# A change to a kernel

A Trainium2 kernel in raw Bass. Each change is traced through the code before it is run; then its result is given, and at the end why.

## The inputs

From the reference program:

~~~python
D_MODEL = 1024
BATCH = 1
SEQ = 1024
DEPTH = 1
MIX_DIM = D_MODEL
RWKV_HEADS = 8
RWKV_HEAD_DIM = 64
RWKV_DIM = RWKV_HEADS * RWKV_HEAD_DIM
LORA_W = 64
LORA_A = 64
LORA_G = 128
DIFF_HEADS = 4
DIFF_HEAD_DIM = 64
DIFF_DIM = DIFF_HEADS * 2 * DIFF_HEAD_DIM
RWKV_COLS = 3 * RWKV_DIM + LORA_W + LORA_A + LORA_G
DIFF_COLS = 3 * DIFF_DIM
IN_COLS = RWKV_COLS + DIFF_COLS
Q_BLOCK = 128
D_FF = 2816
CONV_WIDTH = 3
DECAY_SCALE = math.exp(-0.5)
RWKV_LN_EPS = 64e-5
NORM_EPS = 1e-6
SUBLN_EPS = 1e-5
NEG_INF = -1e30
CHUNK = 64
HEAD_DIM = 64
H_FOX = 8
H_CHK = 8
W_FOX = H_FOX * HEAD_DIM
W_CHK = H_CHK * HEAD_DIM
LEFT_CHUNKS = 8
MAX_REL = 128
N_REL = 2 * MAX_REL + 1
N_BRANCH = 2
D_FF_2 = 4 * D_MODEL
EPS = 1e-6
NEG = -1e30
N_IN = 3 * W_FOX + H_FOX + 3 * W_CHK + N_BRANCH * D_MODEL
SPLITS = tuple(np.cumsum([W_FOX, W_FOX, W_FOX, H_FOX, W_CHK, W_CHK, W_CHK]).tolist())
_drawn_inputs = setup_inputs
def setup_inputs(seed=0):
    out = dict(first_inputs(seed))
    for name, value in second_inputs(seed + 1).items():
        if name != "x":
            out[name + "_2"] = value
    return out
def setup_inputs(seed=0):
    import zlib
    import numpy as np
    out = dict(_drawn_inputs(seed))
    spreads = {}
    factors = {'k_k': 8.0,
     'ln_x_b': 5.452,
     'lambda_q1': 8.0,
     'conv_b': 3.24,
     'norm1_2': 8.0,
     'rel_bias_2': 3.632,
     'norm2_2': 4.076,
     'final_norm_2': 2.673}
    for name, (base, spread) in spreads.items():
        noise = np.random.default_rng([zlib.crc32(name.encode()), seed]).standard_normal(out[name].shape)
        drawn = base * np.exp(spread * noise) if base else spread * noise
        out[name] = __import__('jax').numpy.asarray(drawn.astype(out[name].dtype))
    for name, factor in factors.items():
        out[name] = (out[name] * factor).astype(out[name].dtype)
    return out
~~~

## The kernel

This version passes the check below. Parts that the changes do not touch are left out, as marked.

~~~python
import math
from contextlib import ExitStack
import numpy as np
import concourse.bass as bass
from concourse import mybir
F32 = mybir.dt.float32
F32R = mybir.dt.float32r
ALU = mybir.AluOpType
ACT = mybir.ActivationFunctionType
AX_X = mybir.AxisListType.X
P = 128
T = 1024
D = 1024
KT = D // P
TT = T // P
HALF = 512
# ... lines 17 to 21 left out
FF_TILES = D_FF // P
FF2_TILES = 4096 // P
IN_TILES = 26
# ... lines 25 to 36 left out
N_REL = 2 * P + 1
REL = BAND + P - 1
# ... lines 39 to 52 left out
U_IN = 0
U_OUT = U_IN + IN_TILES
U_UP = U_OUT + KT
U_FA = U_UP + 2 * FF_TILES
U_QKV2 = U_FA + 1
U_BRANCH = U_QKV2 + 40
U_OUT2 = U_BRANCH + KT
U_UP2 = U_OUT2 + KT
# ... lines 61 to 63 left out
CHUNK = 64
class Steps:
    def __init__(self, sem, names):
        self.sem, self.names, self.at = sem, names, 0
# ... lines 68 to 82 left out
def build_program(nc, a, out):
    ctx = ExitStack()
    with ctx:
        base = 16512
        KB = 1024
        def at(name, offset_kb, shape, dt=F32):
            return nc.alloc_sbuf_tensor_at(name, shape, dt, offset=base + int(offset_kb * KB))
        def sem(name):
            return ctx.enter_context(nc.semaphore(name))
        def dram(name, shape):
            return nc.dram_tensor(name, shape, F32, kind="Internal").ap()
        xh = at("xh", 0, [P, KT, T], F32R)
        xl = at("xl", 32, [P, KT, T], F32R)
        wh = at("wh", 64, [P, 2, KT, P], F32R)
        wl = at("wl", 72, [P, 2, KT, P], F32R)
# ... lines 98 to 110 stand in the diff
        unshifted = [at("unshifted0", 120, [P, T]), at("unshifted1", 140, [P, T])]
        stage = at("stage", 153, [P, 2, T])
# ... lines 113 to 118 left out
        hres = at("hres", 148, [P, 2, T])
        draw = at("draw", 104, [P, 2, D])
        dh = at("dh", 88, [P, 2, D], F32R)
        dl = at("dl", 96, [P, 2, D], F32R)
        dh_last = at("dh_last", 0, [P, 2, D], F32R)
        dl_last = at("dl_last", 8, [P, 2, D], F32R)
# ... lines 125 to 140 left out
        ps = ctx.enter_context(nc.psum_tensor("ps", [P, 8, HALF], F32))
        def bank2(slot):
            return ps[:, 2 * slot:2 * slot + 2, :]
# ... lines 144 to 235 left out
        lam_dots = at("lam_dots", 201.5, [1, 4])
# ... lines 237 to 242 left out
        src_stored = [sem(f"src_stored{s}") for s in range(2)]
        x_hi = sem("x_hi")
# ... lines 245 to 252 stand in the diff
        w_lo = sem("w_lo")
        mm_done = sem("mm_done")
        evac_done = sem("evac_done")
# ... lines 256 to 260 left out
        def col(name, i, n=1):
            return cols[:, COL[name] + i:COL[name] + i + n]
        def col_at(name, i):
            return cols[:, bass.ds(COL[name] + i, 1)]
        def w_cols(w, col0, rows=D):
            return w[0:rows, bass.ds(col0, P)].rearrange("(k p) c -> p k c", p=P)
        def load_w(sp, n, s, source, first=False):
            if not first:
                sp.wait_ge(w_lo, n - 1)
            sp.dma_start(wraw[:, s, :, :], source).then_inc(w_loaded[s], 16)
        def split_hi(act, n, s, first=False):
            act.wait_ge(w_loaded[s], 8 * (n - s) + 16)
            if not first:
                act.wait_ge(mm_done, n - 1)
            nc.scalar.activation(wh[:, s, :, :], wraw[:, s, :, :], ACT.Copy).then_inc(w_hi, 1)
        def split_lo(pool, n, s, first=False):
            pool.wait_ge(w_hi, n + 1)
            nc.gpsimd.tensor_tensor(wl[:, s, :, :], wraw[:, s, :, :], wh[:, s, :, :].bitcast(F32),
                                    ALU.subtract).then_inc(w_lo, 1)
        def unit_products(pe, n, s, ready=None, first=False, x=None, before=None):
            hi, lo = x or (xh, xl)
            pe.wait_ge(w_lo, n + 1)
            if not first:
                pe.wait_ge(evac_done, n - 1)
            for kt in range(KT):
                if before is not None:
                    before(kt)
                if ready is not None:
                    pe.wait_ge(x_lo, ready + kt + 1)
                mm = three_products(2 * s, wh[:, s, kt, :], wl[:, s, kt, :], hi[:, kt, :], lo[:, kt, :],
                                    kt == 0, kt == KT - 1)
            mm.then_inc(mm_done, 1)
        def three_products(bank, w_hi_, w_lo_, x_hi_, x_lo_, start, stop):
            for w, x, k in ((w_hi_, x_hi_, 0), (w_hi_, x_lo_, 1), (w_lo_, x_hi_, 2)):
                for h in range(2):
                    mm = nc.tensor.matmul(ps[:, bank + h, :], w, x[:, h * HALF:(h + 1) * HALF],
                                          start=start and k == 0, stop=stop and k == 2)
            return mm
        def square_act(act, q, tile):
# ... lines 300 to 313 stand in the diff
                if q:
                    dve.wait_ge(stat_root, q // KT)
                nc.vector.tensor_copy(ss[:, :], sq[:, q % 2, :]).then_inc(ss_done, 1)
            else:
                dve.wait_ge(ss_done, q)
                nc.vector.tensor_tensor(ss[:, :], ss[:, :], sq[:, q % 2, :], ALU.add).then_inc(ss_done, 1)
        def prep_act(act, r, q, gain, ready):
            kt, s = r % KT, r % 2
            act.wait_ge(ready[0], ready[1])
            nc.scalar.activation(xh[:, kt, :], src[:, s, :], ACT.Identity, scale=col(gain, kt)).then_inc(x_hi, 1)
            square_act(act, q, src[:, s, :])
        def prep_dve(dve, r, q, gain, sums=False):
            kt, s = r % KT, r % 2
            dve.wait_ge(x_hi, r + 1)
            nc.vector.scalar_tensor_tensor(out=xl[:, kt, :], in0=src[:, s, :], scalar=col(gain, kt),
                                           in1=xh[:, kt, :].bitcast(F32), op0=ALU.mult, op1=ALU.subtract)\
                .then_inc(x_lo, 1)
            if sums:
# ... lines 332 to 351 stand in the diff
        rkv_ready = sem("rkv_ready")
        gate_w_ready = sem("gate_w_ready")
        masks = sem("masks")
        lora_act = sem("lora_act")
        rk_heads_ready = sem("rk_heads_ready")
        NBLK = TT
# ... lines 358 to 360 left out
        ROWS = [slice(0, CHUNK), slice(CHUNK, P)]
# ... lines 362 to 364 left out
        pre_root = Steps(sem("pre_root"), ["ksq", "r0", "r1"])
# ... lines 366 to 400 left out
        def prepare_pe(pe, j, what):
            mm = nc.tensor.matmul
            if what == "lora0" or what == "lora1":
                h = int(what[-1])
                half = slice(h * HALF, (h + 1) * HALF)
# ... lines 406 to 439 left out
        def scores_pe(pe, j, first=False):
# ... lines 441 to 471 left out
        def level_pe(pe, j, l, what):
# ... lines 473 to 489 left out
            for b in range(NBLK):
                for hh in range(2):
                    for r in range(2):
                        of = 1 - r if crossed(l - 1, hh) else r
# ... lines 494 to 529 left out
        def out_first(pe, tiles):
            n = U_OUT
            for kt in tiles:
# ... lines 533 to 538 left out
                mm = three_products(0, wh[:, n % 2, kt, :], wl[:, n % 2, kt, :], xh[:, kt, :], xl[:, kt, :], kt == 0, kt == 3)
# ... lines 540 to 683 left out
        def prepare_act(act, j, what):
            if what[:4] == "lora":
                h = int(what[-1])
                half = slice(h * HALF, (h + 1) * HALF)
# ... lines 688 to 741 left out
        def ln_act(act, j):
            for h in range(2):
                out_pe.wait(act, f"tY{h}", j)
                out_act.done(fn_act(y_mix[:, h * HALF:(h + 1) * HALF], ps[:, out_bank(j) + 4 * h, :], ACT.Identity,
                                    bias=col("ln_x_b", j), scale=col("ln_x_w", j)), f"ln{h}")
# ... lines 747 to 870 left out
        def level_dve(dve, j, l):
            for hh in range(2):
# ... lines 873 to 877 left out
                add = ps[:, 4 * hh, :].rearrange("p (b c) -> p b c", b=NBLK)
# ... lines 879 to 1016 left out
        lam_dve = sem("lam_dve")
        lam_act = sem("lam_act")
        lam_pe = sem("lam_pe")
# ... lines 1020 to 1116 left out
        def d1_program_pe(pe):
            mm = nc.tensor.matmul
# ... lines 1119 to 1230 left out
        def d1_program_act(act):
# ... lines 1232 to 1245 left out
            def scale(b, n):
# ... lines 1247 to 1254 left out
            def root(b):
# ... lines 1256 to 1317 left out
        def d1_program_dve(dve):
# ... lines 1319 to 1377 left out
            def shift(count=None):
                for u in shifts[:count]:
# ... lines 1380 to 1385 left out
                    else:
                        of = unshifted[u - 12]
# ... lines 1388 to 1497 left out
        PAIRS, FOX_PAIRS = 8, 4
# ... lines 1499 to 1502 left out
        def bias_part(b, n):
            size = P * len(keys_of(b, n))
            first = P * (4 - n) if b >= FOX_PAIRS and n < 4 else 0
# ... lines 1506 to 1538 left out
        TURN_BANK = turn_banks()
# ... lines 1540 to 1590 left out
        QKV2 = 24
# ... lines 1592 to 1616 left out
        def a2_program_pe(pe):
            mm = nc.tensor.matmul
# ... lines 1619 to 1642 left out
            def scores(b, n):
# ... lines 1644 to 1650 left out
                first, size = keys[0] * P, len(keys) * P
# ... lines 1652 to 1782 left out
        def turned_copy(eng, steps, b, n, m, g):
            count = min(4, len(keys_of(b, n)) - 4 * g)
            first = keys_of(b, n)[0] + 4 * g
# ... lines 1786 to 1790 left out
            of = ps[:, TURN_BANK[b, n, m, g], 0:count * P].rearrange("p (k q) -> p k q", k=count)
# ... lines 1792 to 1874 left out
        def a2_loads(sp, b):
            j = b % FOX_PAIRS
            q0 = j if b < FOX_PAIRS else 8 + j
# ... lines 1878 to 1889 left out
            for m in range(2):
                row = (cneg_d[2 * j + m:2 * j + m + 1, :] if b < FOX_PAIRS else rel_d[2 * j + m:2 * j + m + 1])
# ... lines 1892 to 1921 left out
        h_loaded = [sem(f"h_loaded{s}") for s in range(2)]
        scaled = sem("scaled")
        added = sem("added")
# ... lines 1925 to 1951 left out
        out_sum = sem("out_sum")
        out_root = sem("out_root")
# ... lines 1954 to 1977 stand in the diff
                act.dma_start(residual[kt], src[:, kt % 2, :]).then_inc(src_stored[kt % 2], 16)
        def post_norm_loads(sp, k):
            for s in range(2):
                sp.wait_ge(src_stored[s], 16 * 4 * (k + 1))
            for kt in range(KT):
                if kt >= 2:
                    sp.wait_ge(added, KT * k + kt - 1)
                sp.dma_start(hres[:, kt % 2, :], residual[kt]).then_inc(h_loaded[kt % 2], 16)
# ... lines 1986 to 1989 left out
        def split_down_hi(act, d):
            act.wait_ge(d_loaded, 16 * d + 16)
            act.wait_ge(down_done, KT * d + 1)
            nc.scalar.activation(dh[:, :, :], draw[:, :, :], ACT.Copy).then_inc(d_hi, 1)
# ... lines 1994 to 1997 left out
        def split_last_hi(act, d, units):
            act.wait_ge(d_loaded, 16 * d + 16)
            act.wait_ge(mm_done, units)
            nc.scalar.activation(dh_last[:, :, :], draw[:, :, :], ACT.Copy).then_inc(d_hi, 1)
# ... lines 2002 to 2005 left out
        def down_products(pe, steps, c, d, par, hi=None, lo=None):
# ... lines 2007 to 2009 left out
            for m in range(KT):
                if m != 1:
                    pe.wait_ge(down_added, KT * d + max(m - 1, 0) + 1)
                for kt in range(2):
                    mm = three_products(4 + 2 * (m % 2), hi[:, kt, m * P:(m + 1) * P], lo[:, kt, m * P:(m + 1) * P],
                                        fh[:, par, kt, :], fl[:, par, kt, :], kt == 0, kt == 1)
                mm.then_inc(down_done, 1)
        def token_products(pe, steps, c, d, par, hi=None, lo=None):
# ... lines 2018 to 2020 left out
            for m in range(TT):
                if m != 1:
                    pe.wait_ge(down_added, KT * d + max(m - 1, 0) + 1)
                t = slice(m * P, (m + 1) * P)
                for kt in range(2):
                    mm = three_products(4 + 2 * (m % 2), fh[:, par, kt, t], fl[:, par, kt, t], hi[:, kt, :],
                                        lo[:, kt, :], kt == 0, kt == 1)
                mm.then_inc(down_done, 1)
# ... lines 2029 to 2037 stand in the diff
                                         rt[:, s, t * P:(t + 1) * P], ident[:, :])
            mm.then_inc(rt_turned, 1)
        def turned_residual_act(act, kt):
            act.wait_ge(rt_turned, kt + 1)
            nc.scalar.activation(y[:, :, kt * P:(kt + 1) * P].rearrange("p (a t) c -> p a t c", a=2),
                                 bank2(2 + kt % 2).rearrange("p a (t c) -> p a t c", t=4), ACT.Copy)\
                .then_inc(y_turned, 1)
        def last_down_add(dve, d):
            dve.wait_ge(gain_loaded, 16)
            for m in range(TT + 1):
                if m < TT:
                    dve.wait_ge(down_done, KT * d + m + 2)
                    nc.vector.tensor_tensor(y[:, m, :], bank2(2 + m % 2), y[:, m, :], ALU.add).then_inc(down_added, 1)
                if m:
                    t = m - 1
                    dve.wait_ge(out_root, m)
                    nc.vector.reciprocal(token_rstd[:, t:t + 1], token_ss[:, t:t + 1]).then_inc(out_rstd, 1)
# ... lines 2055 to 2058 left out
        def token_roots_act(act, d):
            for m in range(TT):
# ... lines 2061 to 2064 left out
                nc.scalar.activation(token_ss[:, m:m + 1], token_ss[:, m:m + 1], ACT.Sqrt, bias=small[:, 0:1],
                                     scale=1.0 / D).then_inc(out_root, 1)
        def add_one(dve, d, m):
            dve.wait_ge(down_done, KT * d + m + 2)
            nc.vector.tensor_tensor(y[:, m, :], bank2(2 + m % 2), y[:, m, :], ALU.add).then_inc(down_added, 1)
        def down_add(dve, d, squares=None):
            for m in range(KT):
                add_one(dve, d, m)
# ... lines 2073 to 2080 stand in the diff
                square_act(act, q0 + m, y[:, m, :])
        ff1_act = Steps(sem("ff1_act"), [f"{x}{t}" for t in range(2) for x in ("cg", "cv", "ge", "h")])
        ff1_dve = Steps(sem("ff1_dve"), [f"{x}{t}" for t in range(2) for x in ("ag", "bg", "av", "bv", "m", "l")])
        ff2_act = Steps(sem("ff2_act"), [f"h{t}" for t in range(2)])
        ff2_dve = Steps(sem("ff2_dve"), [f"{x}{t}" for t in range(2) for x in ("r", "l")])
        def ff1_dve_chunk(dve, c, par, d=None, last=None):
            for t in range(2):
                for r, x in enumerate("gv"):
                    k = 2 * t + r
                    n = U_UP + 4 * c + k
                    tile = 2 * c + t + FF_TILES * r
                    dve.wait_ge(mm_done, n + 1)
# ... lines 2093 to 2099 left out
                    nc.vector.tensor_tensor(ub[:, r, 2:T + 2], bank2(r), rstd[:, :], ALU.mult).then_inc(evac_done, 1)
# ... lines 2101 to 2104 left out
                    for back, name in ((1, "a"), (2, "b")):
# ... lines 2106 to 2109 left out
                        ff1_dve.done(nc.vector.scalar_tensor_tensor(
                            out=cb[:, r, :], in0=ub[:, r, 2 - back:T + 2 - back],
                            scalar=col_at("conv_w", (2 - back) * 2 * FF_TILES + tile), in1=cb[:, r, :],
                            op0=ALU.mult, op1=ALU.add), f"{name}{x}{t}")
                if t == 0 and d is not None:
                    for m in range(1, KT):
                        add_one(dve, d, m)
                if t and last is not None:
# ... lines 2118 to 2121 left out
                if t and last is not None:
                    add_one(dve, last, 2)
                ff1_act.wait(dve, f"h{t}", c)
                ff1_dve.done(nc.vector.tensor_tensor(fl[:, par, t, :], cb[:, 1, :],
                                                     fh[:, par, t, :].bitcast(F32), ALU.subtract), f"l{t}")
# ... lines 2127 to 2133 stand in the diff
                for r, x in enumerate("gv"):
# ... lines 2135 to 2141 stand in the diff
                    else:
                        ff1_dve.wait_iterations(act, c)
                    apart(act)
                    ff1_act.done(nc.scalar.activation(cb[:, r, :], ub[:, r, 2:T + 2], ACT.Identity,
                                                      scale=col_at("conv_w", 2 * 2 * FF_TILES + tile),
                                                      bias=col_at("conv_b", tile)), f"c{x}{t}")
                ff1_dve.wait(act, f"bg{t}", c)
                ff1_act.done(nc.scalar.activation(cb[:, 0, :], cb[:, 0, :], ACT.Gelu_apprx_tanh), f"ge{t}")
                ff1_dve.wait(act, f"m{t}", c)
                if not isinstance(c, int) or c >= 1:
                    act.wait_ge(down_done, KT * (c - 1) + 1)
                ff1_act.done(nc.scalar.activation(fh[:, par, t, :], cb[:, 1, :], ACT.Copy), f"h{t}")
            if last:
                split_last_hi(act, c, U_FA)
        def ff2_dve_chunk(dve, c, par, d=None, last=None):
            for t in range(2):
                n = U_UP2 + 2 * c + t
                dve.wait_ge(mm_done, n + 1)
# ... lines 2160 to 2164 left out
                nc.vector.tensor_tensor(cb[:, 0, :], bank2((U_UP2 + t) % 2), rstd[:, :], ALU.mult)\
                    .then_inc(evac_done, 1)
                dve.wait_ge(evac_done, n + 1)
# ... lines 2168 to 2180 left out
        def ff2_act_chunk(act, c, par, last=False, first=False):
# ... lines 2182 to 2198 left out
        def _(sp):
# ... lines 2200 to 2329 left out
            gain = a["final_gain"]
# ... lines 2331 to 2343 left out
        def _(pool):
# ... lines 2345 to 2348 left out
            nc.gpsimd.memset(ones[:, :], 1.0).then_inc(consts, 1)
            nc.gpsimd.memset(small[:, 0:1], NORM_EPS).then_inc(consts, 1)
            pool.wait_ge(consts, 3)
            nc.gpsimd.memset(small[:, 1:2], RWKV_LN_EPS).then_inc(consts, 1)
# ... lines 2353 to 2355 left out
                                    base=0, pattern=[[-1, P]], channel_multiplier=1).then_inc(consts, 1)
            for h in range(2):
                pool.wait_ge(consts, 6 + h)
                nc.gpsimd.memset(headones[64 * h:64 * h + 64, 64 * h:64 * h + 64], 1.0).then_inc(consts, 1)
            pool.wait_ge(consts, 8)
            made = [0]
            def mask(ins):
                ins.then_inc(masks, 1)
                made[0] += 1
                pool.wait_ge(masks, made[0])
# ... lines 2366 to 2369 left out
            for h in range(2):
                rows = ROWS[h]
                for k, op in enumerate((ALU.is_gt, ALU.is_ge)):
# ... lines 2373 to 2384 left out
            pool.wait_ge(x_lo, 8)
# ... lines 2386 to 2401 left out
            for j in range(RWKV_TILES):
                rwkv_pool(pool, j)
                if j == 0:
# ... lines 2405 to 2413 stand in the diff
                    if k == 4:
                        split_down_lo(pool, c)
                    split_lo(pool, U_UP + 4 * c + k, k % 2)
# ... lines 2417 to 2423 stand in the diff
            pool.wait_ge(rel_loaded, 16)
            nc.gpsimd.memset(rel[:, 0:REL - N_REL + 1], 0.0).then_inc(fa_set, 1)
            nc.gpsimd.memset(rel[:, REL:REL_ROW], 0.0).then_inc(fa_set, 1)
            pool.wait_ge(fa_set, 3)
            first = REL - N_REL + 1
            nc.gpsimd.tensor_scalar(rel[:, 0:first], rel[:, 0:first], rel[:, first:first + 1], None, ALU.add)\
# ... lines 2430 to 2434 left out
            for u in range(QKV2):
                split_lo(pool, U_QKV2 + 2 + u, (U_QKV2 + u) % 2)
# ... lines 2437 to 2452 left out
        def _(act):
# ... lines 2454 to 2457 left out
            nc.scalar.activation(small[:, 4:5], col("diff_subln", 0), ACT.Copy, scale=1.0 - LAM_INIT)\
                .then_inc(lam_act, 1)
            act.wait_ge(lam_dve, 2)
            nc.scalar.activation(lam_dots[:, 0:2], lam_dots[:, 0:2], ACT.Exp).then_inc(lam_act, 1)
            for s in range(2):
                split_hi(act, s, s, first=True)
            for kt in range(KT):
                s = kt % 2
# ... lines 2466 to 2471 stand in the diff
                act.wait_ge(evac_done, u + 1)
                if u < 8:
                    if u >= 2:
                        act.wait_ge(hi1_stored[s], 16 * (u // 2))
                    nc.scalar.activation(hs1[:, s, :], stage1[:, s, :], ACT.Copy).then_inc(hl1_hi, 1)
# ... lines 2477 to 2482 left out
            for j in range(RWKV_TILES):
                rwkv_act(act, j)
                if j == 0:
                    split_hi(act, IN_TILES + 1, 1)
            for kt in range(KT):
                n = U_OUT + kt
                split_hi(act, n + 2, n % 2)
                act.wait_ge(mm_done, n + 1)
# ... lines 2491 to 2500 stand in the diff
                    ff1_act_chunk(act, c, (1 + h) % 2)
# ... lines 2502 to 2511 stand in the diff
            nc.scalar.activation(fa_abs[:, :], fa_abs[:, :], ACT.Exp, scale=-1.0).then_inc(fa_act, 1)
            act.wait_ge(fa_act, 2)
            nc.scalar.activation(fa_abs[:, :], fa_abs[:, :], ACT.Ln, bias=ones[0:FOX_HEADS, 0:1]).then_inc(fa_act, 1)
            act.wait_ge(tri_made, 2)
            nc.scalar.activation(tri_r[:, :], tri[:, :], ACT.Copy).then_inc(a2_consts, 1)
            nc.scalar.activation(ident_r[:, :], ident[:, :], ACT.Copy).then_inc(a2_consts, 1)
            for u in range(QKV2):
                k = u % 2
                split_hi(act, U_QKV2 + 2 + u, (U_QKV2 + k) % 2)
                act.wait_ge(evac_done, U_QKV2 + 1 + u)
                if of_qk(u):
# ... lines 2523 to 2525 left out
                    nc.scalar.activation(hs[:, k, :], stage[:, k, :], ACT.Copy).then_inc(hl_hi, 1)
# ... lines 2527 to 2531 left out
            for m in range(KT):
# ... lines 2533 to 2536 left out
                split_hi(act, n + 2, n % 2)
                act.wait_ge(merged_done, m + 1)
                nc.scalar.activation(xh2[:, m, :], merged[:, m % 2, :], ACT.Copy).then_inc(m_hi, 1)
            for kt in range(KT):
                n = U_OUT2 + kt
# ... lines 2542 to 2548 stand in the diff
                    c = 2 * i + 1 + h
                    ff2_act_chunk(act, c, (1 + h) % 2)
# ... lines 2551 to 2553 left out
        def _(pe):
            for steps in (pre_pe, pre_norm, sc_pe, rw_pe, out_pe, d1_pe, a2_pe):
                steps.start(pe)
# ... lines 2557 to 2563 stand in the diff
                s = kt % 2
                if kt >= 2:
                    pe.wait_ge(src_ready, kt - 1)
                for t in range(TT):
                    mm = nc.tensor.transpose(ps[:, 2 * s + t // 4, t % 4 * P:t % 4 * P + P],
                                             xin[:, t, kt * P:(kt + 1) * P], ident[:, :])
                mm.then_inc(xt_done, 1)
                if kt:
# ... lines 2572 to 2579 stand in the diff
            pe.wait_ge(lora_act, 2)
            for b in range(NBLK):
                scores_of_block(pe, 0, b)
            scores_pe(pe, 0, first=True)
            for j in range(RWKV_TILES):
                rwkv_pe(pe, j)
# ... lines 2586 to 2594 stand in the diff
                    if k == 2:
                        down_products(pe, ff1_dve, c - 1, c - 1, h)
                    unit_products(pe, U_UP + 4 * c + k, k % 2)
            with pe.Fori(0, DOWN1 // 2 - 1) as i:
                for h in range(2):
                    up_chunk(2 * i + 1 + h, h)
            up_chunk(DOWN1 - 2, 0)
            for k in range(4):
# ... lines 2603 to 2611 stand in the diff
            for m in range(KT):
                n = U_BRANCH + m
                s = n % 2
                pe.wait_ge(w_lo, n + 1)
                pe.wait_ge(evac_done, n - 1 if m else n)
                for kt in range(KT):
                    if m == 0 and kt < PAIRS - 1:
                        pe.wait_ge(park_loaded[kt], 32)
                    elif m == 0:
                        a2_dve.wait(pe, f"xl{PAIRS - 1}1", 0)
                    b = kt // 4
                    mm = three_products(4 * b + 2 * s, wh[:, s, kt, :], wl[:, s, kt, :], xh[:, kt, :], xl[:, kt, :],
                                        kt % 4 == 0, kt % 4 == 3)
                mm.then_inc(mm_done, 1)
            for n in range(U_OUT2, U_UP2):
# ... lines 2627 to 2636 stand in the diff
            def chunk(c, h):
                for k in range(2):
                    if k:
                        token_products(pe, ff2_dve, c - 1, DOWN1 - 1 + c, h)
                    unit_products(pe, U_UP2 + 2 * c + k, (U_UP2 + k) % 2)
            chunk(2, 1)
            with pe.Fori(1, DOWN2 // 2 - 1) as i:
# ... lines 2644 to 2646 left out
            for k in range(2):
                unit_products(pe, U_UP2 + 2 * c + k, (U_UP2 + k) % 2)
# ... lines 2649 to 2651 left out
        def _(dve):
            for steps in (pre_dve, pre_sum, sc_dve, rw_dve, out_dve, d1_dve, a2_dve, ff1_dve,
                          ff2_dve):
# ... lines 2655 to 2660 stand in the diff
                    dve.wait_ge(lam_dve, k)
                nc.vector.tensor_tensor_reduce(lam_tmp[:, :], lam_row[:, 128 * k:128 * k + 64],
                                               lam_row[:, 128 * k + 64:128 * k + 128], 1.0, 0.0, ALU.mult, ALU.add,
                                               lam_dots[:, k:k + 1]).then_inc(lam_dve, 1)
            dve.wait_ge(lam_act, 2)
            nc.vector.scalar_tensor_tensor(out=lam_dots[:, 2:3], in0=lam_dots[:, 1:2], scalar=-LAM_INIT,
                                           in1=lam_dots[:, 0:1], op0=ALU.add, op1=ALU.subtract).then_inc(lam_dve, 1)
            dve.wait_ge(lam_pe, 1)
            nc.vector.tensor_copy(small[:, 2:3], ps[:, 4, 0:1]).then_inc(lam_dve, 1)
            dve.wait_ge(cols_ready, 16)
            for kt in range(KT + 1):
                s = kt % 2
                if kt < KT:
                    dve.wait_ge(xt_done, kt + 1)
                    if kt >= 2:
                        dve.wait_ge(x_lo, kt - 1)
                        dve.wait_ge(x_sq, kt - 1)
                        dve.wait_ge(src_stored[s], 16 * (kt // 2))
                    nc.vector.tensor_copy(src[:, s, :], bank2(s)).then_inc(src_ready, 1)
# ... lines 2680 to 2685 stand in the diff
                stage1_free(dve, u)
                if u < 4:
                    nc.vector.scalar_tensor_tensor(out=stage1[:, k, :], in0=bank2(k), scalar=0.125, in1=rstd[:, :],
                                                   op0=ALU.mult, op1=ALU.mult).then_inc(evac_done, 1)
                else:
                    nc.vector.tensor_tensor(stage1[:, k, :], bank2(k), rstd[:, :], ALU.mult).then_inc(evac_done, 1)
# ... lines 2692 to 2702 stand in the diff
            dve.wait_ge(ub_pads, 2)
            ff1_dve_chunk(dve, 0, 0)
            dve.wait_ge(y_zero, KT)
            with dve.Fori(0, DOWN1 // 2 - 1) as i:
                for h in range(2):
                    c = 2 * i + 1 + h
                    ff1_dve_chunk(dve, c, (1 + h) % 2, c - 1)
            ff1_dve_chunk(dve, DOWN1 - 2, 1, DOWN1 - 3)
# ... lines 2711 to 2718 stand in the diff
            nc.vector.tensor_tensor(fa[:, :], ps[0:FOX_HEADS, 0:2, :].rearrange("p a n -> p (a n)"),
                                    rstd[0:FOX_HEADS, :], ALU.mult).then_inc(evac_done, 1)
            dve.wait_ge(fa_loaded, 16)
            dve.wait_ge(evac_done, U_FA + 1)
            nc.vector.tensor_scalar(fa[:, :], fa[:, :], small[0:FOX_HEADS, 5:6], None, ALU.add).then_inc(fa_dve, 1)
# ... lines 2724 to 2730 left out
            nc.vector.tensor_tensor_scan(cneg[:, :], fa_ones[:, :], fa[:, :], 0.0, ALU.mult, ALU.add)\
                .then_inc(fa_dve, 1)
            for u in range(QKV2):
                n, k = U_QKV2 + u, u % 2
                dve.wait_ge(mm_done, n + 1)
                stage_free(dve, u)
                if u % 12 < 4:
                    nc.vector.scalar_tensor_tensor(out=stage[:, k, :], in0=bank2(n % 2), scalar=0.125, in1=rstd[:, :],
                                                   op0=ALU.mult, op1=ALU.mult).then_inc(evac_done, 1)
                else:
                    nc.vector.tensor_tensor(stage[:, k, :], bank2(n % 2), rstd[:, :], ALU.mult)\
                        .then_inc(evac_done, 1)
            a2_program_dve(dve)
            for m in range(KT):
                n = U_BRANCH + m
                s = n % 2
                dve.wait_ge(mm_done, n + 1)
# ... lines 2748 to 2756 left out
                nc.vector.tensor_tensor(merged[:, m % 2, :], merged[:, m % 2, :], gated[:, m % 2, :], ALU.add)\
                    .then_inc(merged_done, 1)
                dve.wait_ge(merged_done, m + 1)
                dve.drain().then_inc(evac_done, 1)
# ... lines 2761 to 2763 left out
            for kt in range(KT):
                n, r, s = U_OUT2 + kt, 24 + kt, kt % 2
                dve.wait_ge(mm_done, n + 1)
                dve.wait_ge(h2_loaded[s], 16 * (kt // 2 + 1))
                dve.wait_ge(src_stored[s], 16 * (r // 2))
                if kt >= 2:
# ... lines 2770 to 2777 stand in the diff
            dve.wait_ge(y_turned, KT)
            with dve.Fori(0, DOWN2 // 2 - 1) as i:
# ... lines 2780 to 2806 left out
~~~

## The check

Each version is built for the chip and then run in the instruction-level simulator with its race detector on. The run must end, and the outputs must be finite and agree with the reference within bounds. A version can fail by a data race, a semaphore race, a deadlock, NaN or inf, wrong values, a read of memory that it has not written, or a refusal by the build. The simulator fills memory that was never written with NaN and refuses most reads of bytes that still belong to an earlier tile.

## Change 1, to the kernel above

~~~diff
--- before.py
+++ after.py
@@ -98,13 +98,16 @@
         wraw = at("wraw", 80, [P, 2, KT, P])
         cols = at("cols", 204, [P, NCOLS])
         ident = at("ident", 205.25, [P, P])
-        ones = at("ones", 205.75, [P, P])
+        spread_even = at("spread_even", 205.75, [P, P])
+        spread_odd = at("spread_odd", 207, [P, P])
+        ones = at("ones", 207.5, [P, 32])
         headones = at("headones", 206.25, [P, P])
         small = at("small", 206.75, [P, 64])
         rstd = at("rstd", 144, [P, T])
         src = at("src", 184, [P, 2, T])
         sq = at("sq", 192, [P, 2, T])
         ss = at("ss", 200, [P, T])
+        root = at("root", 200, [P, T // 4])
         y = at("y", 112, [P, KT, T])
         xin = at("xin", 112, [P, TT, D])
         shifted = at("shifted", 148, [P, T + 8])
@@ -245,8 +248,10 @@
         x_sq = sem("x_sq")
         x_lo = sem("x_lo")
         ss_done = sem("ss_done")
-        stat_sum = sem("stat_sum")
         stat_root = sem("stat_root")
+        spread_set = sem("spread_set")
+        spread_done = sem("spread_done")
+        rstd_copied = sem("rstd_copied")
         rstd_ready = sem("rstd_ready")
         w_loaded = [sem(f"w_loaded{s}") for s in range(2)]
         w_hi = sem("w_hi")
@@ -300,14 +305,36 @@
             if q >= 2:
                 act.wait_ge(ss_done, q - 1)
             nc.scalar.activation(sq[:, q % 2, :], tile, ACT.Square).then_inc(x_sq, 1)
+        STAT_BANK = 4
+        QUARTERS = [slice(32 * q, 32 * q + 32) for q in range(4)]
+        QUARTER_TOKENS = [slice(q * T // 4, (q + 1) * T // 4) for q in range(4)]
+        def quarter_sums(of, start, stop):
+            for q in range(4):
+                mm = nc.tensor.matmul(ps[QUARTERS[q], STAT_BANK, 0:T // 4], ones[:, :], of[:, QUARTER_TOKENS[q]],
+                                      start=start, stop=stop)
+            return mm
         def square_sum_pe(pe, q):
             if q and q % KT == 0:
                 pe.wait_ge(stat_root, q // KT)
             pe.wait_ge(x_sq, q + 1)
-            for h in range(2):
-                mm = nc.tensor.matmul(ps[:, 6 + h, :], ones[:, :], sq[:, q % 2, h * HALF:(h + 1) * HALF],
-                                      start=q % KT == 0, stop=q % KT == KT - 1)
-            mm.then_inc(ss_done, 1)
+            quarter_sums(sq[:, q % 2, :], q % KT == 0, q % KT == KT - 1).then_inc(ss_done, 1)
+        def post_sums_pe(pe, q):
+            pe.wait_ge(stat_root, q // KT)
+            pe.wait_ge(ss_done, q + KT - 1)
+            quarter_sums(ss, True, False)
+            pe.wait_ge(x_sq, q + KT)
+            quarter_sums(sq[:, 1, :], False, True).then_inc(ss_done, 1)
+        spread = bank2(3)
+        def spread_pe(pe, k):
+            pe.wait_ge(rstd_ready, k + 1)
+            for w, half in ((spread_even, 0), (spread_odd, 1)):
+                for r in range(2):
+                    mm = nc.tensor.matmul(ps[:, 6 + r, half * T // 4:(half + 1) * T // 4], w[ROWS[r], :], root[ROWS[r], :],
+                                          start=True, stop=True)
+            mm.then_inc(spread_done, 1)
+        def rstd_copy_act(act, k):
+            act.wait_ge(spread_done, k + 1)
+            nc.scalar.activation(rstd[:, :], spread, ACT.Copy).then_inc(rstd_copied, 1)
         def square_sum_dve(dve, q):
             dve.wait_ge(x_sq, q + 1)
             if q % KT == 0:
@@ -332,20 +359,36 @@
                 square_sum_dve(dve, q)
         def apart(eng):
             eng.sem_inc(marks, 1)
-        def stat_products(pe, sums):
-            pe.wait_ge(ss_done, sums)
-            for h in range(2):
-                mm = nc.tensor.matmul(ps[:, 6 + h, :], ones[:, :], ss[:, h * HALF:(h + 1) * HALF],
-                                      start=True, stop=True)
-            mm.then_inc(stat_sum, 1)
-        def stat_root_act(act, k, sums=None):
-            act.wait_ge(*((ss_done, KT * (k + 1)) if sums is None else (stat_sum, sums)))
-            nc.scalar.activation(rstd[:, :], bank2(3), ACT.Sqrt, bias=small[:, 0:1], scale=1.0 / D)\
+        def stat_root_act(act, k):
+            act.wait_ge(ss_done, KT * (k + 1))
+            nc.scalar.activation(root[:, :], ps[:, STAT_BANK, 0:T // 4], ACT.Sqrt, bias=small[:, 0:1], scale=1.0 / D)\
                 .then_inc(stat_root, 1)
         def stat_reciprocal(dve, k):
             dve.wait_ge(stat_root, k + 1)
-            nc.vector.reciprocal(rstd[:, :], rstd[:, :]).then_inc(rstd_ready, 1)
-            dve.wait_ge(rstd_ready, k + 1)
+            nc.vector.reciprocal(root[:, :], root[:, :]).then_inc(rstd_ready, 1)
+        def paced_units(pe, n, s, r0, q0, k):
+            def products(u, kt):
+                t = (s + u) % 2
+                return three_products(2 * t, wh[:, t, kt, :], wl[:, t, kt, :], xh[:, kt, :], xl[:, kt, :],
+                                      kt == 0, kt == KT - 1)
+            for kt in range(KT):
+                square_sum_pe(pe, q0 + kt)
+                if kt == 0:
+                    pe.wait_ge(w_lo, n + 1)
+                    pe.wait_ge(evac_done, n - 1)
+                pe.wait_ge(x_lo, r0 + kt + 1)
+                mm = products(0, kt)
+                if kt == 3:
+                    pe.wait_ge(w_lo, n + 2)
+                    pe.wait_ge(evac_done, n)
+                if 3 <= kt < KT - 1:
+                    products(1, kt - 3)
+            mm.then_inc(mm_done, 1)
+            for kt in range(4, KT):
+                if kt == 6:
+                    spread_pe(pe, k)
+                mm = products(1, kt)
+            mm.then_inc(mm_done, 1)
         lora_ready = sem("lora_ready")
         gl_ready = sem("gl_ready")
         lora_w_ready = sem("lora_w_ready")
@@ -1954,24 +1997,25 @@
         out_rstd = sem("out_rstd")
         out_ready = sem("out_ready")
         out_stored = sem("out_stored")
-        def post_scale(dve, kt, gain):
-            nc.vector.scalar_tensor_tensor(out=y[:, kt, :], in0=y[:, kt, :], scalar=col(gain, kt), in1=rstd[:, :],
-                                           op0=ALU.mult, op1=ALU.mult).then_inc(scaled, 1)
-        def post_norm(dve, post_gain, r0, q0, pre_gain):
-            post_scale(dve, 0, post_gain)
+        def post_scale(dve, kt):
+            nc.vector.tensor_tensor(y[:, kt, :], y[:, kt, :], spread, ALU.mult).then_inc(scaled, 1)
+        def post_add(dve, k, kt, gain, r0, q0):
+            s = kt % 2
+            dve.wait_ge(scaled, KT * k + kt + 1)
+            dve.wait_ge(h_loaded[s], 16 * (4 * k + kt // 2 + 1))
+            dve.wait_ge(x_lo, r0 + kt - 1)
+            dve.wait_ge(x_sq, q0 + kt - 1)
+            dve.wait_ge(src_stored[s], 16 * ((r0 + kt) // 2))
+            nc.vector.scalar_tensor_tensor(out=src[:, s, :], in0=y[:, kt, :], scalar=col(gain, kt), in1=hres[:, s, :],
+                                           op0=ALU.mult, op1=ALU.add).then_inc(added, 1)
+        def post_norm(dve, k, post_gain, r0, q0, pre_gain):
+            dve.wait_ge(spread_done, 2 * k + 2)
+            post_scale(dve, 0)
             for kt in range(KT):
+                post_add(dve, k, kt, post_gain, r0, q0)
                 if kt + 1 < KT:
-                    post_scale(dve, kt + 1, post_gain)
+                    post_scale(dve, kt + 1)
                 prep_dve(dve, r0 + kt, q0 + kt, pre_gain)
-        def post_norm_pool(pool, k, r0, q0):
-            for kt in range(KT):
-                s = kt % 2
-                pool.wait_ge(scaled, KT * k + kt + 1)
-                pool.wait_ge(h_loaded[s], 16 * (4 * k + kt // 2 + 1))
-                pool.wait_ge(x_lo, r0 + kt - 1)
-                pool.wait_ge(x_sq, q0 + kt - 1)
-                pool.wait_ge(src_stored[s], 16 * ((r0 + kt) // 2))
-                nc.gpsimd.tensor_tensor(src[:, s, :], y[:, kt, :], hres[:, s, :], ALU.add).then_inc(added, 1)
         def post_norm_act(act, k, r0, q0, pre_gain):
             for kt in range(KT):
                 prep_act(act, r0 + kt, q0 + kt, pre_gain, (added, KT * k + kt + 1))
@@ -2029,9 +2073,11 @@
         def turn_residual(pe, kt):
             s = kt % 2
             pe.wait_ge(rt_loaded[s], 16 * (kt // 2 + 1))
-            if kt == 1:
+            if kt == 0:
                 pe.wait_ge(stat_root, 6)
-            elif kt:
+            elif kt == 1:
+                pe.wait_ge(rstd_copied, 4)
+            else:
                 pe.wait_ge(y_turned, kt - 1)
             for t in range(TT):
                 mm = nc.tensor.transpose(ps[:, 4 + 2 * s + t // 4, t % 4 * P:t % 4 * P + P],
@@ -2073,8 +2119,6 @@
                 if squares is not None:
                     if m:
                         square_sum_dve(dve, squares + m - 1)
-            if squares is not None:
-                square_sum_dve(dve, squares + KT - 1)
         def y_squares_act(act, d, q0):
             for m in range(KT):
                 act.wait_ge(down_added, KT * d + m + 2)
@@ -2127,7 +2171,7 @@
                 if t and last is not None:
                     for m in range(3, KT):
                         add_one(dve, last, m)
-        def ff1_act_chunk(act, c, par, last=False):
+        def ff1_act_chunk(act, c, par, last=False, begun=False):
             for t in range(2):
                 if t and not last:
                     split_down_hi(act, c)
@@ -2135,7 +2179,8 @@
                     k = 2 * t + r
                     n = U_UP + 4 * c + k
                     tile = 2 * c + t + FF_TILES * r
-                    split_hi(act, n + 2, r)
+                    if k or not begun:
+                        split_hi(act, n + 2, r)
                     act.wait_ge(evac_done, n + 1)
                     if t:
                         ff1_dve.wait(act, "l0", c)
@@ -2405,9 +2450,8 @@
                     split_lo(pool, IN_TILES + 1, 1)
             for n in range(U_OUT + 2, U_UP + 2):
                 split_lo(pool, n, n % 2)
-            post_norm_pool(pool, 0, 8, 16)
+            pool.wait_ge(x_lo, 16)
             for kt in range(KT):
-                pool.wait_ge(added, kt + 1)
                 nc.gpsimd.memset(y[:, kt, :], 0.0).then_inc(y_zero, 1)
             with pool.Fori(0, DOWN1 - 1) as c:
                 for k in range(2, 6):
@@ -2417,7 +2461,6 @@
             for k in range(2, 6):
                 split_lo(pool, U_UP + 4 * (DOWN1 - 1) + k, k % 2)
             split_last_lo(pool, DOWN1 - 1)
-            post_norm_pool(pool, 1, 16, 32)
             split_lo(pool, U_QKV2 + 1, (U_QKV2 + 1) % 2)
             pool.wait_ge(x_lo, 24)
             nc.gpsimd.memset(fa_ones[:, :], 1.0).then_inc(fa_set, 1)
@@ -2466,6 +2509,7 @@
                 prep_act(act, kt, kt, "ln_attn_pre", (src_ready, kt + 1))
                 act.dma_start(residual[kt], src[:, s, :]).then_inc(src_stored[s], 16)
             stat_root_act(act, 0)
+            rstd_copy_act(act, 0)
             for u in range(FIRST1):
                 s = u % 2
                 split_hi(act, u + 2, s)
@@ -2491,10 +2535,12 @@
                 nc.scalar.activation(y[:, kt, :], bank2(n % 2), ACT.Copy).then_inc(evac_done, 1)
                 act.wait_ge(evac_done, n + 1)
                 square_act(act, 8 + kt, y[:, kt, :])
-            stat_root_act(act, 1, 1)
+            stat_root_act(act, 1)
             post_norm_act(act, 0, 8, 16, "ln_ffn_pre")
             stat_root_act(act, 2)
-            ff1_act_chunk(act, 0, 0)
+            split_hi(act, U_UP + 2, 0)
+            rstd_copy_act(act, 2)
+            ff1_act_chunk(act, 0, 0, begun=True)
             with act.Fori(0, DOWN1 // 2 - 1) as i:
                 for h in range(2):
                     c = 2 * i + 1 + h
@@ -2502,10 +2548,11 @@
             ff1_act_chunk(act, DOWN1 - 2, 1)
             ff1_act_chunk(act, DOWN1 - 1, 0, last=True)
             y_squares_act(act, DOWN1 - 1, 24)
-            stat_root_act(act, 3, 2)
+            stat_root_act(act, 3)
             post_norm_act(act, 1, 16, 32, "norm1_2")
+            stat_root_act(act, 4)
             split_hi(act, U_FA + 2, U_FA % 2)
-            stat_root_act(act, 4)
+            rstd_copy_act(act, 4)
             act.wait_ge(fa_dve, 2)
             nc.scalar.activation(fa_abs[:, :], fa[:, :], ACT.Abs).then_inc(fa_act, 1)
             act.wait_ge(fa_act, 1)
@@ -2542,7 +2589,8 @@
                 split_hi(act, n + 2, n % 2)
                 prep_act(act, 24 + kt, 40 + kt, "norm2_2", (evac_done, n + 1))
                 act.dma_start(residual[kt], src[:, kt % 2, :]).then_inc(src_stored[kt % 2], 16)
-            stat_root_act(act, 5, 3)
+            stat_root_act(act, 5)
+            rstd_copy_act(act, 5)
             ff2_act_chunk(act, 0, 0, first=True)
             with act.Fori(0, DOWN2 // 2 - 1) as i:
                 for h in range(2):
@@ -2557,7 +2605,9 @@
             pe.sem_inc(down_done, 1)
             pe.wait_ge(consts, 8)
             pe.wait_ge(lam_dve, 3)
-            nc.tensor.matmul(ps[:, 4, 0:1], ones[0:1, :], lam_dots[:, 2:3], start=True, stop=True).then_inc(lam_pe, 1)
+            pe.wait_ge(spread_set, 6)
+            nc.tensor.matmul(ps[:, 4, 0:1], spread_even[0:1, :], lam_dots[:, 2:3], start=True, stop=True).then_inc(lam_pe, 1)
+            pe.wait_ge(lam_dve, 4)
             for s in range(2):
                 pe.wait_ge(x_loaded[s], 16 * TT // 2)
             for kt in range(KT):
@@ -2572,8 +2622,8 @@
                     square_sum_pe(pe, kt - 1)
             square_sum_pe(pe, KT - 1)
             pe.wait_ge(src_ready, KT)
-            for s in range(2):
-                unit_products(pe, s, s, 0, first=True)
+            unit_products(pe, 0, 0, 0, first=True)
+            unit_products(pe, 1, 1, 0, first=True, before=lambda kt: spread_pe(pe, 0) if kt == 4 else None)
             for n in range(2, FIRST1):
                 unit_products(pe, n, n % 2)
             d1_program_pe(pe)
@@ -2586,9 +2636,10 @@
             out_first(pe, (7, 3))
             for n in range(U_OUT + 1, U_UP):
                 unit_products(pe, n, n % 2)
-            stat_products(pe, 16)
-            unit_products(pe, U_UP, 0, 8, before=lambda kt: square_sum_pe(pe, 16 + kt))
-            for k in range(1, 4):
+            post_sums_pe(pe, 8)
+            spread_pe(pe, 1)
+            paced_units(pe, U_UP, 0, 8, 16, 2)
+            for k in range(2, 4):
                 unit_products(pe, U_UP + k, k % 2)
             def up_chunk(c, h):
                 for k in range(4):
@@ -2603,9 +2654,11 @@
                 unit_products(pe, U_UP + 4 * (DOWN1 - 1) + k, k % 2)
             down_products(pe, ff1_dve, DOWN1 - 2, DOWN1 - 2, 1)
             down_products(pe, ff1_dve, DOWN1 - 1, DOWN1 - 1, 0, dh_last, dl_last)
-            stat_products(pe, 32)
-            unit_products(pe, U_FA, 0, 16, before=lambda kt: square_sum_pe(pe, 32 + kt))
-            with pe.Fori(0, QKV2 // 2) as i:
+            post_sums_pe(pe, 24)
+            spread_pe(pe, 3)
+            paced_units(pe, U_FA, 0, 16, 32, 4)
+            unit_products(pe, U_QKV2 + 1, U_FA % 2)
+            with pe.Fori(1, QKV2 // 2) as i:
                 for k in range(2):
                     unit_products(pe, U_QKV2 + 2 * i + k, (U_QKV2 + k) % 2)
             a2_program_pe(pe)
@@ -2627,10 +2680,14 @@
                 unit_products(pe, n, n % 2, x=(xh2, xl2),
                               before=lambda kt: pe.wait_ge(m_lo, kt + 1) if n == U_OUT2 else None)
             unit_products(pe, U_UP2, U_UP2 % 2, 24)
-            stat_products(pe, 48)
+            post_sums_pe(pe, 40)
+            def among(k, kt):
+                if k == 1 and kt == 2:
+                    spread_pe(pe, 5)
+                if kt % 2:
+                    turn_residual(pe, 4 * k - 4 + kt // 2)
             for k in (1, 2):
-                unit_products(pe, U_UP2 + k, (U_UP2 + k) % 2,
-                              before=lambda kt: turn_residual(pe, 4 * k - 4 + kt // 2) if kt % 2 else None)
+                unit_products(pe, U_UP2 + k, (U_UP2 + k) % 2, before=lambda kt: among(k, kt))
             pe.wait_ge(y_turned, KT)
             token_products(pe, ff2_dve, 0, DOWN1, 0)
             unit_products(pe, U_UP2 + 3, (U_UP2 + 3) % 2)
@@ -2655,6 +2712,12 @@
                 steps.start(dve)
             dve.sem_inc(down_added, 1)
             nc.vector.memset(shifted[:, 0:1], 0.0).then_inc(shift_done, 1)
+            for k, w in enumerate((spread_even, spread_odd)):
+                nc.vector.memset(w[:, :], 0.0).then_inc(spread_set, 1)
+                dve.wait_ge(spread_set, 3 * k + 1)
+                for r in range(2):
+                    row = 64 * r + 32 * k
+                    nc.vector.memset(w[row:row + 1, :], 1.0).then_inc(spread_set, 1)
             dve.wait_ge(lam_loaded, 16)
             for k in range(2):
                 if k:
@@ -2680,6 +2743,7 @@
                 if kt:
                     prep_dve(dve, kt - 1, kt - 1, "ln_attn_pre")
             stat_reciprocal(dve, 0)
+            dve.wait_ge(rstd_copied, 1)
             for u in range(FIRST1):
                 k = u % 2
                 dve.wait_ge(mm_done, u + 1)
@@ -2692,11 +2756,12 @@
             d1_program_dve(dve)
             for j in range(RWKV_TILES):
                 rwkv_dve(dve, j)
-            for kt in range(KT):
+            for kt in range(KT - 1):
                 square_sum_dve(dve, 8 + kt)
             stat_reciprocal(dve, 1)
-            post_norm(dve, "ln_attn_post", 8, 16, "ln_ffn_pre")
+            post_norm(dve, 0, "ln_attn_post", 8, 16, "ln_ffn_pre")
             stat_reciprocal(dve, 2)
+            dve.wait_ge(rstd_copied, 2)
             for s in range(2):
                 dve.wait_ge(src_stored[s], 16 * 8)
                 nc.vector.memset(ub[:, s, 0:2], 0.0).then_inc(ub_pads, 1)
@@ -2711,8 +2776,9 @@
             ff1_dve_chunk(dve, DOWN1 - 1, 0, last=DOWN1 - 2)
             down_add(dve, DOWN1 - 1, 24)
             stat_reciprocal(dve, 3)
-            post_norm(dve, "ln_ffn_post", 16, 32, "norm1_2")
+            post_norm(dve, 1, "ln_ffn_post", 16, 32, "norm1_2")
             stat_reciprocal(dve, 4)
+            dve.wait_ge(rstd_copied, 3)
             dve.wait_ge(mm_done, U_FA + 1)
             for s in range(2):
                 dve.wait_ge(src_stored[s], 16 * 12)
@@ -2770,8 +2836,9 @@
                     dve.wait_ge(x_sq, 40 + kt - 1)
                     dve.wait_ge(x_lo, r - 1)
                 nc.vector.tensor_tensor(src[:, s, :], bank2(n % 2), hres2[:, s, :], ALU.add).then_inc(evac_done, 1)
-                prep_dve(dve, r, 40 + kt, "norm2_2", sums=True)
+                prep_dve(dve, r, 40 + kt, "norm2_2", sums=kt < KT - 1)
             stat_reciprocal(dve, 5)
+            dve.wait_ge(rstd_copied, 4)
             for s in range(2):
                 dve.wait_ge(src_stored[s], 16 * 16)
             ff2_dve_chunk(dve, 0, 0)
~~~

### Trace

1. Hunks in diff order.
   - Tiles: `ones` becomes [P,32] at 207.5. `spread_even` takes 205.75, `spread_odd` takes 207, and `root` [P,256] at 200 aliases `ss`.
   - Semaphores: `stat_sum` is removed. `spread_set`, `spread_done` and `rstd_copied` are added.
   - Statistics: `quarter_sums` (bank 4), `post_sums_pe`, `spread_pe` (banks 6 and 7) and `rstd_copy_act`. `stat_root_act` and `stat_reciprocal` now work on `root`. `paced_units` is new.
   - Post norm: the adds move from Pool to DVE. `post_scale` reads PSUM.
   - `turn_residual`: new waits. `down_add`: the last square is dropped. `ff1_act_chunk`: gains `begun`.
   - Pool: both post norms are removed, and `wait_ge(x_lo, 16)` is added before the `y` memsets.
   - ACT, PE and DVE programs: calls reordered to match, `rstd_copied` waits 1 to 4, the spread memsets, and QKV2 `Fori` starting at 1.

2. Space. `spread_even` is 205.75–206.25, `headones` 206.25–206.75, `small` 206.75–207, `spread_odd` 207–207.5 and `ones` 207.5–207.625. The end is 16512 + 212608 = 229120 bytes, under 229376. These tiles are disjoint. Tiles in left-out lines cannot be compared.

3. Setup. DVE zeroes `spread_even` (`spread_set` 1), waits 1, and sets rows 0 and 64 (3). It zeroes `spread_odd` (4), waits 3*1+1 = 4, and sets rows 32 and 96 (6). PE waits for 6. The lambda product reads `spread_even[0:1, :]`, and row 0 is all ones. Bank 4 is now also the statistics bank. Can the sums overwrite lambda before DVE copies it? `lam_dve` counts 2, 3, then 4 at the copy from PSUM, and `pe.wait_ge(lam_dve, 4)` closes that.

4. Quarter sums. `ones[:, :]` has 32 columns and the output is `ps[32q:32q+32, 4, 0:256]`, so M=32, N=256, with start partition 0, 32, 64 or 96. The Trainium skill's PSUM page says a starting matmul clears the bank only on the quadrants it writes, so four open groups in four quadrants do not disturb one another. Column tiles may share a bank. In `post_sums_pe` the four starts on `ss` precede the four accumulations of `sq[:, 1, :]`, each in its own quadrant. All 128 rows of `root` are then written.

5. Spread. For r=0 the even weights pick row 0 (tokens 0–255) into bank 6, columns 0–255. The odd weights pick row 32 (tokens 256–511) into columns 256–511. For r=1, rows 64 and 96 give tokens 512–1023 in bank 7. The order matches `bank2(3)`. Do two row tiles collide in one bank? Rows 0–63 write only bank 6 and rows 64–127 only bank 7, so no. The second start in a bank clears only written-bits, and nothing accumulates later. Zero weights multiply finite roots.

6. Phase 0. PE sums q=0..7, so `ss_done` is 8. ACT writes `root` (`stat_root` 1) and DVE inverts it (`rstd_ready` 1). PE spreads at kt=4 of unit 1 (`spread_done` 1), and ACT copies (`rstd_copied` 1). The delayed `split_hi` of unit 2 is not needed by units 0 or 1, so there is no cycle. DVE's `rstd_copied` wait covers its first `rstd` read.

7. Phase 1. DVE sums q=8..14, taking `ss_done` to 15. PE waits q+KT-1 = 15 and `x_sq` 16. Slot 1 is right for q=15, and PE makes `ss_done` 16. Does the q=8 write of `ss` hit a `root` still being read? DVE already waited for `rstd_copied` 1, after spread 0. Does ACT's `root` write hit `ss` still being read? It waits for 16, raised by the last PE read. Spread 1 needs `rstd_ready` 2 and makes `spread_done` 2, matching `2 * k + 2` for k=0.

8. Post norm on DVE, k=0.
   - kt=0: `scaled` 1, `h_loaded` 16, `x_lo` 7, `x_sq` 15, `src_stored` 64, all reachable.
   - kt=2: `x_lo` 9, `x_sq` 17 and `src_stored[0]` 80 free slot 0 after kt=0.
   - kt=7: `x_lo` 14, `x_sq` 22, `src_stored[1]` 7+8 = 15, 15//2 = 7, so 112: four plus three stores.
   - `prep_dve` reads `src` after `x_hi`, which follows `added`.
   - `(y*rstd)*gain + h` is the old value. `post_scale` has one PSUM input, which is legal.

9. Removed Pool work. Could the `y` memsets overtake reads by DVE? `x_lo` 16 comes from the last `prep_dve`, behind all eight adds. Phase 3's Pool adds leave `split_lo(80)` waiting on ACT's `split_hi(80)`, which needs `mm_done` 79, reached when U_FA finishes.

10. `paced_units` with n=34 (U_UP). The trip at kt=0 waits `stat_root` 2, `x_sq` 17, `w_lo` 35, `evac_done` 33 and `x_lo` 9. At kt=3 it waits `w_lo` 36 and `evac_done` 34, then starts unit 35 with kt 0 in banks 2 and 3. At kt=6 it does product 3. At kt=7 only unit 34's last product is issued, so `mm` is the right instruction for `mm_done` 35. The tail covers 4..7, with every k-tile once. Weights 35 are split by ACT's `split_hi(act, n + 2, ...)` at n=33 and by Pool's range to U_UP+2, both before any new wait.

11. Phase 2 end. `ss_done` 24 leads to `stat_root` 3 and `rstd_ready` 3. Spread 2 overwrites banks 6 and 7 after DVE's last `post_scale`, since `rstd_ready` 3 is later on DVE. ACT's early `split_hi(U_UP + 2, 0)` waits `mm_done` 35, raised before the spread. `begun=True` suppresses exactly that split again. The first down products need `ff1_dve` results, which follow `rstd_copied` 2, so m=1 writing bank 6 without its own wait is ordered after ACT's copy.

12. Phases 3 and 4. DVE's `down_add` does q=24..30 after add 7, so bank 4 is drained at `ss_done` 31. `post_sums_pe(24)` makes 32, spread 3 makes `spread_done` 4, and `2*1+2` is 4. U_FA is 26+8+44 = 78, slot 0, and U_QKV2 is 79, slot 1. `paced_units` takes both, the next call takes 80 in slot 0, and `Fori(1, 12)` starts at 81. Pool's last loop reaches U_UP+45 = 79, so weights 79 exist. `rstd_copied` reaches 3, as DVE expects.

13. Phase 5. DVE sums q=40..46 (`kt < KT - 1`), making 47, and PE makes 48. `turn_residual(0)` waits `stat_root` 6 before writing bank 4. Spread 5 at kt=2 makes `spread_done` 6, and ACT's copy makes `rstd_copied` 4. `turn_residual(1)` at kt=3 waits for 4 before writing banks 6 and 7. ACT's copy precedes its first turned copy, so neither side waits on a later action of the other.

14. Mixed producers on `ss_done`: could a PE and a DVE increment satisfy each other's waits? PE adds 16, 32 and 48 only after 15, 31 and 47. DVE starts at q=8, 24 and 40 only behind `stat_root` 1, 3 and 5. Values are therefore unique at each wait.

15. Weighing. No printed line shows a fault. The riskiest access is `root` sharing bytes with `ss`, closed by `dve.wait_ge(rstd_copied, ...)` before each new sum and by `ss_done` before each root. Next is reuse of banks 6 and 7, closed by `rstd_ready` and `rstd_copied`. The remaining risk is left-out lines that use bytes at 200 or 207, or wide `ones`. The forecast is a pass.

Verdict before the run: it passes the check (chance of passing: 83 in 100).

### Result

The version passed the check.

## Why change 1 passed

A near version failed with a data race:

~~~text
RaceCondition: Serialization hazard (Pool instruction with Q7 core 0 writing SBUF partitions 32-47 then Pool instruction with Q7 core 2 writing SBUF partitions 32-47): the earlier instruction is Pool instruction #16 and engine Pool is only synchronized with Pool instructions through #14 when the current instruction issues; two Q7 cores both reading, or both writing, the same 16 SBUF partitions at the same time can corrupt data and hang the Pool engine (seen on trn2 hardware). Make the Pool engine wait for the earlier instruction's completion before it issues the current one.
Earlier instruction:
[cut]
~~~

From that version to this one (the hunks that bear on the fault; 12 others are left out):

~~~diff
--- before.py
+++ after.py
@@ -99,5 +99,7 @@
         cols = at("cols", 204, [P, NCOLS])
         ident = at("ident", 205.25, [P, P])
-        ones = at("ones", 205.75, [P, P])
+        spread_even = at("spread_even", 205.75, [P, P])
+        spread_odd = at("spread_odd", 207, [P, P])
+        ones = at("ones", 207.5, [P, 32])
         headones = at("headones", 206.25, [P, P])
         small = at("small", 206.75, [P, 64])
@@ -107,5 +109,4 @@
         ss = at("ss", 200, [P, T])
         root = at("root", 200, [P, T // 4])
-        spread_w = at("spread_w", 207, [P, P])
         y = at("y", 112, [P, KT, T])
         xin = at("xin", 112, [P, TT, D])
@@ -2417,8 +2404,4 @@
                 nc.gpsimd.memset(headones[64 * h:64 * h + 64, 64 * h:64 * h + 64], 1.0).then_inc(consts, 1)
             pool.wait_ge(consts, 8)
-            nc.gpsimd.memset(spread_w[:, :], 0.0).then_inc(spread_set, 1)
-            pool.wait_ge(spread_set, 1)
-            for q in range(4):
-                nc.gpsimd.memset(spread_w[32 * q:32 * q + 1, :], 1.0).then_inc(spread_set, 1)
             made = [0]
             def mask(ins):
@@ -2625,6 +2606,6 @@
             pe.wait_ge(consts, 8)
             pe.wait_ge(lam_dve, 3)
-            pe.wait_ge(spread_set, 5)
-            nc.tensor.matmul(ps[:, 4, 0:1], ones[0:1, :], lam_dots[:, 2:3], start=True, stop=True).then_inc(lam_pe, 1)
+            pe.wait_ge(spread_set, 6)
+            nc.tensor.matmul(ps[:, 4, 0:1], spread_even[0:1, :], lam_dots[:, 2:3], start=True, stop=True).then_inc(lam_pe, 1)
             pe.wait_ge(lam_dve, 4)
             for s in range(2):
@@ -2728,4 +2713,10 @@
             dve.sem_inc(down_added, 1)
             nc.vector.memset(shifted[:, 0:1], 0.0).then_inc(shift_done, 1)
+            for k, w in enumerate((spread_even, spread_odd)):
+                nc.vector.memset(w[:, :], 0.0).then_inc(spread_set, 1)
+                dve.wait_ge(spread_set, 3 * k + 1)
+                for r in range(2):
+                    row = 64 * r + 32 * k
+                    nc.vector.memset(w[row:row + 1, :], 1.0).then_inc(spread_set, 1)
             dve.wait_ge(lam_loaded, 16)
             for k in range(2):
~~~

The near version fails in its set-up of the spread weights. Pool zeroes `spread_w`, waits `spread_set` 1, then issues four one-row memsets at `32 * q` and reaches the masks with no wait after them.

Pool Q7 cores are counted from the operand's start partition. The row-32 memset therefore puts core 0 on partitions 32-47, and an instruction starting at partition 0 puts core 2 there. Counting the wait at #14 as the full memset makes #16 the row-32 memset. The later instruction is likely the first `mask(...)`, whose lines are left out. The deciding rule is the message's: wait for the earlier Pool instruction first. The hazard is real on trn2.

In this version DVE does the work: `nc.vector.memset(w[row:row + 1, :], 1.0)`, with `dve.wait_ge(spread_set, 3 * k + 1)` between zeroing and rows, and PE waits `spread_set` 6. No Pool core writes these tiles. The surviving Pool memsets of `headones`, also at starts 0 and 64, are protected by `pool.wait_ge(consts, 6 + h)` and `pool.wait_ge(consts, 8)`.

`root` on the bytes of `ss` holds through the `rstd_copied` waits and `ss_done`. The simulator pass settles nothing about the chip.

The trace in hindsight. The forecast was right. Step 3 covered the set-up that the near version broke: it counted `spread_set` 1, 3, 4, 6 on DVE and closed PE's read with the wait for 6, though it never weighed the engine that writes the rows. Steps 7, 11 and 13 closed the `root`/`ss` sharing and the reuse of banks 6 and 7. Step 12 is wrong in one detail: `down_add` runs the squares between the adds, so only q=30 follows add 7, while q=24 already follows add 1; its count of `ss_done` 31 stands. Step 8's "old value" holds only up to rounding, since the old code multiplied by the gain before `rstd`. Step 11's claim that the first down products need `ff1_dve` results rests on left-out lines, and step 2 could not compare tiles in left-out lines. The pass leaves no race reported there by the simulator; the chip was not run.

To carry over. When one-row fills at partitions such as 32 or 64 are added on Pool, check for a wait between them and the next Pool instruction that starts at another partition and covers the same 16 partitions; disjoint tiles do not remove that hazard.
